# A change to a kernel

A Trainium2 kernel in Tile. Each change is traced through the code before it is run; then its result is given, and at the end why.

## The inputs

From the reference program:

~~~python
D_MODEL = 1024
BATCH = 1
SEQ = 2048
DEPTH = 1
CHUNK = 64
D_MIX = D_MODEL
D_MLSTM = D_MIX // 2
D_S5 = D_MIX - D_MLSTM
MLSTM_HEADS = 4
MLSTM_HEAD_DIM = D_MLSTM // MLSTM_HEADS
CONV_WIDTH = 4
S5_GROUP = 16
S5_GROUPS = D_S5 // S5_GROUP
S5_STATE = 64
PLE_DIM = 256
N_EXPERT_GROUPS = 4
EXPERTS_PER_GROUP = 8
N_EXPERTS = N_EXPERT_GROUPS * EXPERTS_PER_GROUP
TOP_K = 2
D_EXPERT = D_MODEL // 2
MOE_BLOCK = 128
D_IN = 3 * D_MLSTM + 2 * MLSTM_HEADS + D_S5
DEEPNORM_ALPHA = (2 * DEPTH) ** 0.25
DEEPNORM_BETA = (8 * DEPTH) ** -0.25
EPS = 1e-5
kernel_name = 'hybrid_mlstm_s5_hmoe_deepnorm'
_first_inputs = setup_inputs
_narrow_inputs = setup_inputs
~~~

The reference program's inputs, by name, type and shape:

~~~text
x: float32 [1, 2048, 1024]
p: float32 [1, 1, 2048, 256]
w_in: float32 [1, 1024, 2056]
conv_w: float32 [1, 4, 512]
conv_b: float32 [1, 512]
w_q: float32 [1, 4, 128, 128]
w_k: float32 [1, 4, 128, 128]
b_i: float32 [1, 4]
b_f: float32 [1, 4]
mh_g: float32 [1, 512]
lam_re: float32 [1, 32, 64]
lam_im: float32 [1, 32, 64]
log_dt: float32 [1, 32]
b_re: float32 [1, 32, 64, 16]
b_im: float32 [1, 32, 64, 16]
c_re: float32 [1, 32, 16, 64]
c_im: float32 [1, 32, 16, 64]
d_skip: float32 [1, 32, 16]
w_glu: float32 [1, 512, 512]
b_glu: float32 [1, 512]
s5_g: float32 [1, 512]
w_out: float32 [1, 1024, 1024]
ln1_g: float32 [1, 1024]
ln1_b: float32 [1, 1024]
w_grp: float32 [1, 1024, 4]
b_grp: float32 [1, 4]
w_rt: float32 [1, 1024, 32]
b_rt: float32 [1, 32]
w_eg: float32 [1, 32, 1024, 512]
w_eu: float32 [1, 32, 1024, 512]
w_ed: float32 [1, 32, 512, 1024]
ln2_g: float32 [1, 1024]
ln2_b: float32 [1, 1024]
w_pg: float32 [1, 1024, 1024]
b_pg: float32 [1, 1024]
w_pp: float32 [1, 256, 1024]
ple_g: float32 [1, 1024]
~~~

## The kernel

This version passes the check below. Parts that the changes do not touch are left out, as marked.

~~~python
from contextlib import ExitStack
import concourse.bass as bass
import concourse.tile as tile
from concourse import mybir
from concourse._compat import with_exitstack
F32 = mybir.dt.float32
F32R = mybir.dt.float32r
BF16 = mybir.dt.bfloat16
FP16 = mybir.dt.float16
I32 = mybir.dt.int32
AF = mybir.ActivationFunctionType
OP = mybir.AluOpType
AX = mybir.AxisListType
PSUM = bass.MemoryType.PSUM
DRAM = bass.MemoryType.DRAM
S = 2048
D = 1024
DM = 512
H = 4
DH = 128
NT = 16
E = 32
ALPHA = 2.0 ** 0.25
EPS = 1e-5
PI = 3.141592653589793
class K:
    pass
def psum(k, ctx, **bufs):
    k.pb = bufs
    k.psp = ctx.enter_context(k.tc.tile_pool(name="ps", bufs=1, reuse_waits="tile", space=PSUM))
def ptile(k, tag, shape):
    return k.psp.tile(shape, F32, name=tag, tag=tag, bufs=k.pb[tag])
def split(nc, k, hi, lo, src):
    return (nc.scalar.activation(hi, src, AF.Copy),
            nc.vector.tensor_tensor(lo, src, hi.bitcast(F32), OP.subtract))
def after(k, ctx, insts):
    for i in insts:
        ctx.enter_context(k.tc.issue_after(i.ins))
def mm3(nc, ps, l, r, start, stop):
    nc.tensor.matmul(ps, lhsT=l[0], rhs=r[0], start=start, stop=False)
    nc.tensor.matmul(ps, lhsT=l[0], rhs=r[1], start=False, stop=False)
    nc.tensor.matmul(ps, lhsT=l[1], rhs=r[0], start=False, stop=stop)
def bcast_row(ap, n, parts=128):
    return bass.AP(tensor=ap.tensor, offset=ap.offset, ap=[[0, parts], [1, n]])
# ... lines 45 to 50 stand in the diff
def weight_tile(k, shape, name):
    return k.sb.tile([128, 2] + shape, F32R, name=name, tag="W", bufs=NW)
def weight_units(k, src, kcs, n, per, raw, gain=None):
    nc = k.nc
    units = [weight_tile(k, [per, n], "wsp") for u in range(0, kcs, per)]
    m = max(1, 1024 // n)
    def emit():
        for c in range(0, kcs, m):
            r = raw([128, m, n])
            nc.sync.dma_start(r, src[:, c:c + m, :])
            for j in range(m):
                w = units[(c + j) // per]
# ... lines 63 to 65 left out
                else:
                    gc = gain[:, c + j:c + j + 1]
                    nc.scalar.activation(hi, r[:, j], AF.Copy, scale=gc)
                    nc.vector.scalar_tensor_tensor(lo, r[:, j], gc, hi.bitcast(F32), OP.mult, OP.subtract)
                yield
    def get(kc, a=0, b=n):
        w = units[kc // per]
        return w[:, 0, kc % per, a:b], w[:, 1, kc % per, a:b]
# ... lines 74 to 82 left out
def load_x(k, src, t):
    nc = k.nc
    raw = k.s5.tile([128, 8, 128], F32, name="xraw", tag="xrw", bufs=XR)
    nc.sync.dma_start(raw, src[t])
    xs = k.s5.tile([128, 2, 8, 128], F32R, name="xsp", tag="xs", bufs=2)
    split(nc, k, xs[:, 0], xs[:, 1], raw)
    return xs
def load_x3(k, ins, p, g, tag):
    nc = k.nc
    x = weight_tile(k, [8, 256], "x3")
    for a in range(2):
        raw = p.tile([128, 8, 128], F32, name=tag, tag=tag, bufs=XR if tag == "xrw" else 2)
        nc.sync.dma_start(raw, ins["xt"][2 * g + a])
        split(nc, k, x[:, 0, :, 128 * a:128 * a + 128], x[:, 1, :, 128 * a:128 * a + 128], raw)
    return x
def proj_tile(k, xs, getw, pieces):
    nc = k.nc
    out = []
    for a, b in pieces:
        ps = ptile(k, "mm", [128, 512])
        for kc in range(8):
            mm3(nc, ps[:, 0:b - a], (xs[:, 0, kc], xs[:, 1, kc]), getw(kc, a, b), kc == 0, kc == 7)
# ... lines 105 to 113 left out
def s5_prepare(k, ins):
    nc, sb = k.nc, k.s5
    v = nc.vector
    def small(name, n=16):
        return sb.tile([128, n], F32, name=name, bufs=1)
    prm = sb.tile([128, 3, 16], F32, name="s5prm", bufs=1)
    nc.scalar.dma_start(prm, ins["s5prm"])
    bre = sb.tile([128, 2, 16, 16], F32, name="s5b", bufs=1)
    nc.scalar.dma_start(bre, ins["s5b"])
    cre = k.s5c = sb.tile([128, 2, 16, 16], F32, name="s5c", bufs=1)
    nc.scalar.dma_start(cre, ins["s5c"])
    dcol = k.s5d = sb.tile([32, 16], F32, name="s5d", bufs=1)
    nc.scalar.dma_start(dcol, ins["s5d"])
    eye = k.s5eye = sb.tile([32, 16], F32, name="s5eye", bufs=1)
# ... lines 128 to 147 left out
    cs = sb.tile([128, 2, 16], F32, name="cs", bufs=1)
# ... lines 149 to 154 left out
    P = k.s5P = sb.tile([128, 2, 16, 17], F32, name="s5P", bufs=1)
    tmp = [sb.tile([128, 16, 8], F32, name=f"ptmp{i}", bufs=1) for i in range(4)]
# ... lines 157 to 167 left out
    for j in range(4):
        n = sb.tile([128, 2, 16], F32, name=f"cs{j}", bufs=1)
# ... lines 170 to 196 left out
    bb = k.s5bb = sb.tile([128, 2, 16, 16], F32, name="s5bb", bufs=1)
    t4 = [sb.tile([128, 16, 16], F32, name=f"btmp{i}", tag=f"s5tmp{i}", bufs=1) for i in range(4)]
    crb, cib = (a.unsqueeze(2).to_broadcast([128, 16, 16]) for a in (cr, ci))
    cmul(nc, v, bb[:, 0], bb[:, 1], crb, cib, bre[:, 0], bre[:, 1], t4)
    blk = k.s5blk = sb.tile([128, 2, 16, 32], F32, name="s5blk", bufs=1)
    v.memset(blk, 0.0)
    for g in range(2):
        pp = slice(64 * g, 64 * g + 64)
# ... lines 205 to 207 left out
    ph = k.s5ph = sb.tile([128, 2, 16, 128], F32, name="s5ph", bufs=1)
# ... lines 209 to 213 left out
    while n < 127:
        m = min(n, 127 - n)
        if n == 1:
            t = [sb.tile([128, 16, 64], F32, name=f"pht{i}", tag="T4", bufs=8) for i in range(4)]
# ... lines 218 to 223 left out
def s5_tables(k, q, T):
    nc, sb = k.nc, k.s5
    pr = slice(2 * q, 2 * q + 2)
    P, bb, cc = k.s5P, k.s5bb, k.s5c
    shp = [128, 2, 16, 16]
    wt = sb.tile([128, 2, 2, 256], F32, name="wt", tag="T4", bufs=8)
    tmp = [sb.tile([128, 2, 17, 16], F32, name=f"tmp{i}", tag=f"s5tmp{i}", bufs=1) for i in range(4)]
# ... lines 231 to 238 left out
    T.w = sb.tile([128, 2, 2, 2, 128], F32, name="w", tag="T4", bufs=8)
    for a in range(2):
        ps = ptile(k, "tr", [128, 2, 2, 128])
# ... lines 242 to 244 left out
        nc.scalar.activation(T.w[:, a], ps, AF.Copy)
        yield
    T.ca = sb.tile([128, 2, 2, 272], F32, name="ca", tag="T4", bufs=8)
# ... lines 248 to 250 left out
    gs = sb.tile([32, 2, 368], F32, name="gs", bufs=1)
    nc.vector.memset(gs[:, :, 0:112], 0.0)
    ps = ptile(k, "st", [128, 2, 256])
# ... lines 254 to 257 left out
    nc.scalar.activation(gs[:, :, 112:368], ps[0:32], AF.Copy)
# ... lines 259 to 264 left out
    T.tp = sb.tile([128, 2, 2, 256], F32, name="tp", tag="T4", bufs=8)
    base = k.gd[q]
    for kk in range(8):
        src = bass.AP(tensor=base.tensor, offset=base.offset + 16 * kk,
                      ap=[[368, 16], [16 * 368, 4], [1, 256]])
        nc.sync.dma_start(T.tp[16 * kk:16 * kk + 16].rearrange("p a g n -> p (a g) n"), src)
    yield
def s5_main(k, q, T):
    nc, sb = k.nc, k.s5
    v = nc.vector
    z = sb.tile([128, 16, 64], F32, name="z", tag="T4", bufs=8)
    nc.sync.dma_start(z, k.zd[:, :, 64 * q:64 * q + 64])
    yield
    zg = sb.tile([128, 4, 256], F32, name="zg", tag="T4", bufs=8)
    nc.scalar.activation(zg.rearrange("p g (t c) -> p g t c", c=16),
                         z.rearrange("p t (g c) -> p g t c", c=16), AF.Copy)
    yield
    u = sb.tile([128, 4, 2, 128], F32, name="u", tag="T4", bufs=8)
    for a in range(2):
        ps = ptile(k, "tr", [128, 2, 2, 128])
# ... lines 285 to 288 left out
        nc.scalar.activation(u[:, 2 * a:2 * a + 2], ps, AF.Copy)
        yield
    L = sb.tile([128, 2, 2, 128], F32, name="L", bufs=1)
    for a in range(2):
        ps = ptile(k, "st", [128, 2, 128])
# ... lines 294 to 301 left out
    t = [sb.tile([128, 2, 128], F32, name=f"t{i}", bufs=1) for i in range(4)]
    X = sb.tile([128, 2, 2, 128], F32, name="X", bufs=1)
# ... lines 304 to 310 left out
    Y = sb.tile([128, 2, 2, 128], F32, name="Y", bufs=1)
    for c in range(2):
        for a in range(2):
            v.tensor_tensor_scan(Y[:, c, a], k.s5r16[:, 2 * q + a:2 * q + a + 1].to_broadcast([128, 128]),
                                 X[:, c, a], 0.0, OP.mult, OP.add)
    yield
    S_ = sb.tile([128, 2, 2, 128], F32, name="S", bufs=1)
    v.memset(S_[:, :, :, 0:1], 0.0)
    n = 127
    v.tensor_tensor(t[0][:, :, 0:n], Y[:, 0, :, 0:n], ph[:, 0, :, 0:n], OP.mult)
    v.tensor_tensor(t[1][:, :, 0:n], Y[:, 1, :, 0:n], ph[:, 1, :, 0:n], OP.mult)
    v.tensor_tensor(t[2][:, :, 0:n], Y[:, 0, :, 0:n], ph[:, 1, :, 0:n], OP.mult)
# ... lines 323 to 327 left out
    ps = ptile(k, "yb", [128, 2, 2, 256])
# ... lines 329 to 364 left out
def phase1(k, ins):
    nc = k.nc
    with ExitStack() as ctx:
        psum(k, ctx, mm=2, tr=2, st=2, yb=1)
        k.s5 = ctx.enter_context(k.tc.tile_pool(name="s5", bufs=1, reuse_waits="tile"))
        def raw(s):
            return k.s5.tile(s, F32, name="wraw", tag="xrw", bufs=XR)
# ... lines 372 to 429 left out
def glu_stream(k, ins, p, raw):
# ... lines 431 to 436 left out
    def load(t):
        G[t] = p.tile([128, 512], F32, name="g", bufs=3)
        nc.sync.dma_start(G[t], k.gyd[128 * t:128 * t + 128])
    def tr(t):
        ps = ptile(k, "tr", [128, 4, 128])
        for c in range(4):
            nc.tensor.transpose(ps[:, c], G[t][:, 128 * c:128 * c + 128], k.ident)
        GT[t] = p.tile([128, 2, 4, 128], F32R, name="gt", bufs=2)
        split(nc, k, GT[t][:, 0], GT[t][:, 1], ps)
# ... lines 446 to 449 left out
    for t in range(NT):
# ... lines 451 to 455 left out
        ps = ptile(k, "mm", [128, 512])
# ... lines 457 to 461 left out
        nc.scalar.activation(zb, zb, AF.Tanh, scale=0.5)
        s2 = p.tile([128, 512], F32, name="s2", bufs=2)
        v.scalar_tensor_tensor(s2, zb, 1.0, G[t], OP.add, OP.mult)
        sq = p.tile([128, 2], F32, name="sq", bufs=2)
        nc.scalar.activation(zb, s2, AF.Square, accum_out=sq[:, 0:1])
# ... lines 467 to 469 left out
        nc.scalar.activation(s2, s2, AF.Copy, scale=sq[:, 1:2])
        nc.scalar.dma_start(k.ysd[128 * t:128 * t + 128], s2)
        yield
def gate_prep(k, ins, p):
# ... lines 474 to 480 left out
    ps = ptile(k, "tr", [128, 2, 128])
# ... lines 482 to 487 left out
    nc.scalar.activation(ea, ea, AF.Exp, scale=-1.0)
# ... lines 489 to 509 left out
    pr = ptile(k, "tr", [128, 2, 128])
# ... lines 511 to 522 left out
    pm = ptile(k, "tr", [128, 2, 128])
# ... lines 524 to 526 left out
    pm2 = ptile(k, "tr", [128, 2, 128])
# ... lines 528 to 532 left out
    nc.scalar.activation(bc, bc, AF.Exp, scale=-1.0)
    yield
    pt = ptile(k, "tr", [128, 2, 128])
# ... lines 536 to 540 left out
def mlstm_pass(k, ins):
    nc, v = k.nc, k.nc.vector
    with ExitStack() as ctx:
        psum(k, ctx, mm=4, tr=2, yb=1)
        gp = ctx.enter_context(k.tc.tile_pool(name="gl", bufs=1, reuse_waits="tile"))
        p = ctx.enter_context(k.tc.tile_pool(name="ml", bufs=1, reuse_waits="tile"))
# ... lines 547 to 554 left out
        for a, sc in ((0, 0.5), (1, 0.5 * DH ** -0.5)):
            r, sl = wqr[:, 4 * a:4 * a + 4], slice(4 * a, 4 * a + 4)
            nc.scalar.activation(wq[:, 0, sl], r, AF.Copy, scale=sc)
            v.scalar_tensor_tensor(wq[:, 1, sl], r, sc, wq[:, 0, sl].bitcast(F32), OP.mult, OP.subtract)
        X, UM, Q, KT = {}, {}, {}, {}
        k.mix = Mix(k, ins)
        def load(g):
            X[g] = load_x3(k, ins, p, g, "x3r")
# ... lines 563 to 569 left out
        def um(g):
            UM[g] = k.pre.tile([128, H, 259], F32, name="um", tag="xn", bufs=2)
# ... lines 572 to 576 left out
            for h in range(H):
                ps = ptile(k, "mm", [128, 512])
                for kc in range(8):
                    wh, wl = get_um(kc, 128 * h, 128 * h + 128)
                    mm3(nc, ps[:, 0:256], (wh, wl), (X[g][:, 0, kc], X[g][:, 1, kc]), kc == 0, kc == 7)
                nc.scalar.activation(UM[g][:, h, 3:259], ps[:, 0:256], AF.Copy)
# ... lines 583 to 588 left out
            nc.scalar.activation(c2, acc, AF.Tanh, scale=0.5)
# ... lines 590 to 593 left out
        def qk(g):
# ... lines 595 to 597 left out
            for h in range(H):
                ps = ptile(k, "mm", [128, 2, 256])
                for a in range(2):
                    mm3(nc, ps[:, a], (wq[:, 0, 4 * a + h], wq[:, 1, 4 * a + h]),
                        (cs[:, 0, h], cs[:, 1, h]), True, True)
                nc.scalar.activation(qk_[:, :, h], ps, AF.Copy)
                yield
        def chunk(j):
# ... lines 606 to 614 left out
            nc.sync.dma_start(MB, bass.AP(tensor=m.tensor, offset=m.offset, ap=[[0, 128], [128, 4], [1, 128]]))
# ... lines 616 to 620 left out
            for h in range(H):
                nc.scalar.activation(IB[:, h], MB[:, h], AF.Exp, scale=-1.0, bias=k.mprev[:, 4 * j + h:4 * j + h + 1])
            for h in range(H):
                nc.scalar.activation(Dm[:, h], Dm[:, h], AF.Exp, scale=-1.0, bias=k.gcol[:, 4 * j + h:4 * j + h + 1])
            psS = ptile(k, "tr", [128, H, 128])
            for h in range(H):
                nc.tensor.matmul(psS[:, h], lhsT=kT[:, h], rhs=qT[:, h], start=True, stop=True)
            psK = ptile(k, "tr", [128, H, 128])
# ... lines 629 to 636 left out
            for h in range(H):
                nc.scalar.activation(kn[:, h], psK[:, h], AF.Copy, scale=Dm[:, h, 127:128])
# ... lines 639 to 641 left out
            psA = ptile(k, "yb", [128, H, 256])
# ... lines 643 to 655 left out
            for a in (0, 2):
                psC = ptile(k, "mm", [128, 2, 256])
# ... lines 658 to 669 left out
            v.tensor_scalar(d4[:, 2], d4[:, 2], 4 * EPS, None, OP.add)
            nc.gpsimd.tensor_tensor(d4[:, 3], d4[:, 2], k.mhalf[:, 0:4], OP.pow)
# ... lines 672 to 675 left out
            for h in range(H):
                nc.scalar.activation(y[:, h], t1[:, h], AF.Identity, scale=d4[:, 4, h:h + 1], bias=d4[:, 5, h:h + 1])
            nc.scalar.dma_start(k.ymd[t0:t0 + 128], y.rearrange("p h d -> p (h d)"))
            yield
        def raw(s):
            return p.tile(s, F32, name="wraw", tag="x3r", bufs=2)
        load(1)
        glu = glu_stream(k, ins, gp, raw)
        gate = gate_prep(k, ins, p)
        step(gate, 2)
        for _ in um(0):
            step(gate)
        um1 = um(1)
        for _ in range(4):
            step(um1)
            step(gate)
        drain(gate)
# ... lines 693 to 705 left out
        for g in range(8):
            if g + 2 < 8:
                load(g + 2)
            qs = qk(g + 1) if g + 1 < 8 else none
            us = um(g + 2) if g + 2 < 8 else none
            if g == 6:
                k.get_out, ld = weight_units(k, ins["w_out"], 8, 1024, 2, raw, k.gain)
            for i in range(6):
# ... lines 714 to 733 left out
                if g == 7 and i in MTI:
                    k.mix.tr(MTI.index(i))
            if g == 6:
                k.mix.load(0)
                k.mix.load(1)
            drain(qs)
        drain(ld)
        drain(glu)
def bcast_tile(k, p, src, n, name):
# ... lines 743 to 749 stand in the diff
        v.bn_stats(st[:, i], r[:, 512 * i:512 * i + 512])
    m = p.tile([128, 5], F32, name="lnm", bufs=2)
    v.bn_aggr(m[:, 0:2], st)
    v.tensor_scalar(m[:, 2:3], m[:, 1:2], EPS, None, OP.add)
# ... lines 754 to 760 stand in the diff
    k.lg = p.tile([128, NT, 36], F32, name="lg")
    k.oh = p.tile([128, 2, NT, E], BF16, name="oh")
    c = p.tile([128, 876], F32, name="rconst")
    nc.sync.dma_start(c, ins["c_route"])
    at = 0
    for n, w in (("rc", 76), ("tokid", NT), ("b128", 16), ("keep", 512), ("iota", 128), ("tri", 128)):
        setattr(k, n, c[:, at:at + w])
# ... lines 768 to 776 left out
class Mix:
    def __init__(self, k, ins):
        self.k, self.ins = k, ins
        self.M, self.MT, self.XN = {}, {}, {}
    def load(self, t):
        k, nc = self.k, self.k.nc
        m = self.M[t] = k.pre.tile([128, 1024], F32, name="mix", tag="mix", bufs=2)
        nc.sync.dma_start(m[:, 0:512], k.ymd[128 * t:128 * t + 128])
        nc.sync.dma_start(m[:, 512:1024], k.ysd[128 * t:128 * t + 128])
        self.XN[t] = k.pre.tile([128, 1024], F32, name="xn", tag="xn", bufs=2)
        nc.sync.dma_start(self.XN[t], self.ins["x"][128 * t:128 * t + 128])
    def tr(self, t):
        k = self.k
        mt = self.MT[t] = k.pre.tile([128, 2, 8, 128], F32R, name="mt", tag="mt", bufs=2)
        transpose8(k, self.M[t], mt)
def out_pass(k, ins):
    nc, v = k.nc, k.nc.vector
    with ExitStack() as ctx:
        psum(k, ctx, mm=4, tr=3, st=1)
        p = ctx.enter_context(k.tc.tile_pool(name="op", bufs=1, reuse_waits="tile"))
        get_w = k.get_out
        mix = k.mix
        MT, XN, X1 = mix.MT, mix.XN, {}
        R, XT, LT = {}, {}, {}
        def proj(t, a):
            if a == 0:
                R[t] = p.tile([128, 1024], F32, name="r", tag="r", bufs=2)
            sl = slice(512 * a, 512 * a + 512)
            ps = ptile(k, "mm", [128, 512])
            for kc in range(8):
                mm3(nc, ps, (MT[t][:, 0, kc], MT[t][:, 1, kc]), get_w(kc, 512 * a, 512 * a + 512), kc == 0, kc == 7)
            v.scalar_tensor_tensor(R[t][:, sl], XN[t][:, sl], ALPHA, ps, OP.mult, OP.add)
            if a == 1:
                X1[t] = p.tile([128, 1024], F32, name="x1", tag="x1", bufs=2)
                layer_norm(k, p, R[t], g1, b1, X1[t])
                nc.sync.dma_start(k.x1d[128 * t:128 * t + 128], X1[t])
        def xtr(t):
            XT[t] = p.tile([128, 8, 128], F32, name="x1T", tag="x1T", bufs=2)
            for a in range(2):
                ps = ptile(k, "tr", [128, 4, 128])
                for c in range(4):
                    nc.tensor.transpose(ps[:, c], X1[t][:, 512 * a + 128 * c:512 * a + 128 * c + 128], k.ident)
                nc.scalar.activation(XT[t][:, 4 * a:4 * a + 4], ps, AF.Copy)
        def logits(t):
            ps = ptile(k, "st", [128, 512])
            for kc in range(8):
                nc.tensor.matmul(ps[0:36, 0:128], lhsT=wr[:, kc], rhs=XT[t][:, kc], start=kc == 0, stop=kc == 7)
            LT[t] = p.tile([36, 128], F32, name="lgT", bufs=6)
            nc.scalar.activation(LT[t], ps[0:36, 0:128], AF.Identity, bias=br)
        def router(a):
            ps = ptile(k, "st", [128, 4, 128])
# ... lines 828 to 838 left out
        for t in range(NT):
            if t + 1 < NT and t + 1 >= len(MTI):
                mix.tr(t + 1)
# ... lines 842 to 847 left out
            if t + 2 < NT:
                mix.load(t + 2)
# ... lines 850 to 859 left out
        def raw(s):
            n[0] += 1
            return p.tile(s, F32, name="eraw", tag=("x1", "x1T")[n[0] % 2], bufs=2)
        dispatch(k, ins, ple, raw)
def route(k, p, a, b):
# ... lines 865 to 872 left out
    def first(vals, top, w, m, name):
# ... lines 874 to 890 left out
    og = first(e, me, w4, 4, "g")
# ... lines 892 to 900 left out
    o1 = first(ei, m1, w8, 8, "a")
    v.scalar_tensor_tensor(ei, o1, -3.0e38, ei, OP.mult, OP.add)
    red(m2, ei, OP.max)
    o2 = first(ei, m2, w8, 8, "b")
# ... lines 905 to 908 left out
    v.tensor_tensor(k.ew[:, 0, a:b], me, m1, OP.mult)
    v.tensor_tensor(k.ew[:, 1, a:b], k.ew[:, 0, a:b], m2, OP.mult)
# ... lines 911 to 918 left out
NB = NSTAT + NOVF
def dispatch(k, ins, ple, raw):
    nc, v = k.nc, k.nc.vector
    with ExitStack() as ctx:
        p = ctx.enter_context(k.tc.tile_pool(name="dp", bufs=1, reuse_waits="tile"))
# ... lines 924 to 928 left out
        psT = ptile(k, "tr", [128, 512])
        nc.tensor.matmul(psT, lhsT=k.onesb, rhs=flat, start=True, stop=True)
        psL = ptile(k, "tr", [128, 512])
# ... lines 932 to 940 left out
        pst = ptile(k, "st", [128, 512])
        nc.tensor.transpose(pst[0:E, 0:128], key, k.ident)
        kc = t("kc", E, 1)
        v.tensor_copy(kc, pst[0:E, 0:1])
        lt = t("lt", E, E, dt=BF16)
        v.tensor_scalar(lt, key[0:E], kc, None, OP.is_lt)
        gt = t("gt", E, E)
        v.tensor_scalar(gt, key[0:E], kc, None, OP.is_gt)
        pc = t("pc", E, 1)
        v.tensor_reduce(pc, gt, AX.X, OP.add)
        psp = ptile(k, "st", [128, 512])
# ... lines 952 to 954 left out
        pse = ptile(k, "st", [128, 512])
        nc.tensor.matmul(pse[0:1, 0:E], lhsT=k.ecol, rhs=ohp, start=True, stop=True)
        v.tensor_copy(k.eid[:, 0:E], pse[0:1, 0:E])
        k.moe = Experts(k, ins)
# ... lines 959 to 980 left out
        pso = ptile(k, "st", [128, 512])
# ... lines 982 to 988 left out
        psv = ptile(k, "st", [128, 512])
        nc.tensor.matmul(psv[0:1, 0:E], lhsT=k.ecol, rhs=m1, start=True, stop=True)
        v.tensor_copy(k.eid[:, E:2 * E], psv[0:1, 0:E])
        k.moe.early(2, raw, True)
# ... lines 993 to 1012 left out
        v.tensor_copy(k.dest, de)
        gi = t("gi", 128, 2, NT, dt=I32)
        v.tensor_scalar(gi, k.dest, 7, None, OP.logical_shift_right)
# ... lines 1016 to 1018 left out
        psi = ptile(k, "tr", [128, 512])
# ... lines 1020 to 1029 left out
        with ExitStack() as after_idx:
            after(k, after_idx, [k.idx_done])
            k.moe.early(2, raw, False)
EUNITS = [("g", 0), ("g", 1), ("u", 0), ("u", 1), ("d", 0), ("d", 1)]
RING, RAW = 7, 5
def expert_src(k, ins, reg, name, half):
    w = ins["w_e" + name][bass.ds(reg, 1)]
    if half < 2:
        m = 256 if name == "d" else 512
        w = w[:, m * half:m * half + m]
    return w.rearrange("o (k p) n -> p (o k) n", p=128)
def unit_shape(name):
    return [128, 2, 1024] if name == "d" else [128, 4, 512]
def unit_raw(k, name):
    return k.hp.tile(unit_shape(name), F32, name="eraw", tag="R", bufs=RAW)
def unit_tile(k, name, first):
    s = unit_shape(name)
    if first:
        return weight_tile(k, s[1:], "ew")
    return k.hp.tile([128, 2] + s[1:], F32R, name="ew", tag="H", bufs=RING - NW)
def whole_tile(k, name, first):
    s = [128, 4, 1024] if name == "d" else [128, 8, 512]
    if first:
        return k.sb.tile(s, F32, name="ew", tag="W", bufs=NW)
    return k.hp.tile(s, F32, name="ew", tag="H", bufs=RING - NW)
def unit_split(k, w, raw, pool=False):
    nc = k.nc
    h = nc.scalar.activation(w[:, 0], raw, AF.Copy)
    eng = nc.gpsimd if pool else nc.vector
    return h, eng.tensor_tensor(w[:, 1], raw, w[:, 0].bitcast(F32), OP.subtract)
def unit(k, name, src, first=True):
    raw = unit_raw(k, name)
    k.nc.sync.dma_start(raw, src)
    w = unit_tile(k, name, first)
    unit_split(k, w, raw)
    return w
def early_unit(k, name, src, raw, pool=False):
    w = unit_tile(k, name, True)
    m = 1 if name == "d" else 2
    for h in range(2):
        r = raw([128, m] + unit_shape(name)[2:])
        k.nc.sync.dma_start(r, src[:, m * h:m * h + m])
        unit_split(k, w[:, :, m * h:m * h + m], r, pool)
    return w
def unit_get(units, name, kc, a, b):
    per = 2 if name == "d" else 4
    w = units[name, kc // per]
    return w[:, 0, kc % per, a:b], w[:, 1, kc % per, a:b]
def whole_get(units, name, kc, a, b):
    if (name, 2) in units:
        return units[name, 2][:, kc, a:b]
    per = 2 if name == "d" else 4
    return units["raw", name, kc // per][:, kc % per, a:b]
class Block:
    def __init__(self, k, idx, units, dst):
        self.k, self.idx, self.units, self.dst = k, idx, units, dst
        self.pair = len(units) == 2
    def gather(self, tag="xg"):
        k = self.k
        self.x = k.mp.tile([128, 1024], F32, name="xg", tag=tag, bufs=2)
        return k.nc.gpsimd.indirect_dma_start(out=self.x, out_offset=None, in_=k.x1d,
                                              in_offset=bass.IndirectOffsetOnAxis(ap=self.idx, axis=0))
    def tr(self):
        k = self.k
        if self.pair:
            self.xt = k.mp.tile([128, 8, 128], F32, name="xt", tag="xt", bufs=2)
        else:
            self.xt = k.mp.tile([128, 2, 8, 128], F32R, name="xt", tag="xt", bufs=2)
        return transpose8(k, self.x, self.xt, self.pair)
    def mm(self, ps, x, name, kc, a, start, stop):
        mm = self.k.nc.tensor.matmul
        if self.pair:
            for j, u in enumerate(self.units):
                sl = slice(64 * j, 64 * j + 64)
                mm(ps[sl], lhsT=x[:, kc, sl], rhs=whole_get(u, name, kc, a, a + 512), start=start, stop=stop)
        else:
            w = unit_get(self.units[0], name, kc, a, a + 512)
            for i, (l, r) in enumerate(((0, 0), (0, 1), (1, 0))):
                mm(ps, lhsT=x[:, l, kc], rhs=w[r], start=start and i == 0, stop=stop and i == 2)
    def up(self, name):
        k = self.k
        ps = ptile(k, "mm", [128, 512])
        for kc in range(8):
            self.mm(ps, self.xt, name, kc, 0, kc == 0, kc == 7)
            if kc == 3:
                yield
        if name == "g":
            self.h = k.mp.tile([128, 512], F32, name="h", bufs=4)
# ... lines 1118 to 1120 left out
    def ht(self):
        k = self.k
        ps = ptile(k, "tr", [128, 4, 128])
        for c in range(4):
            k.nc.tensor.transpose(ps[:, c], self.h[:, 128 * c:128 * c + 128], k.ident)
        if self.pair:
            self.hT = k.mp.tile([128, 4, 128], F32, name="hT", tag="hT", bufs=2)
            k.nc.scalar.activation(self.hT, ps, AF.Copy)
        else:
            self.hT = k.mp.tile([128, 2, 4, 128], F32R, name="hT", tag="hT", bufs=2)
            split(k.nc, k, self.hT[:, 0], self.hT[:, 1], ps)
    def down(self):
        k = self.k
        y = k.mp.tile([128, 1024], F32, name="y", tag="y", bufs=2)
        for a in range(2):
            ps = ptile(k, "yo", [128, 512])
            for kc in range(4):
                self.mm(ps, self.hT, "d", kc, 512 * a, kc == 0, kc == 3)
            k.nc.scalar.activation(y[:, 512 * a:512 * a + 512], ps, AF.Copy)
# ... lines 1140 to 1142 left out
def transpose8(k, x, xt, plain=False):
    for a in range(2):
        ps = ptile(k, "tr", [128, 4, 128])
        for c in range(4):
            k.nc.tensor.transpose(ps[:, c], x[:, 512 * a + 128 * c:512 * a + 128 * c + 128], k.ident)
        if plain:
            k.nc.scalar.activation(xt[:, 4 * a:4 * a + 4], ps, AF.Copy)
        else:
            last = split(k.nc, k, xt[:, 0, 4 * a:4 * a + 4], xt[:, 1, 4 * a:4 * a + 4], ps)
    return None if plain else last
def overflow(k, ins):
    nc = k.nc
    n = nc.values_load(k.nov[0:1, 0:1], min_val=0, max_val=NOVF)
    rows = k.yb.rearrange("(g p) n -> g p n", p=128)
    with k.tc.For_i(0, n, 1) as i:
        reg = nc.sync.value_load(k.eid[0:1, bass.ds(i + E, 1)], min_val=0, max_val=E - 1)
        ic = k.mp.tile([128, 1], I32, name="ic")
        nc.vector.tensor_copy(ic, k.idx[:, bass.ds(i + NSTAT, 1)])
        units = {}
        b = Block(k, ic, [units], rows[bass.ds(i + NSTAT, 1)].rearrange("o p n -> p (o n)"))
        b.gather("y")
        b.tr()
        for name in "gud":
            for half in range(2):
                units[name, half] = unit(k, name, expert_src(k, ins, reg, name, half), False)
            if name == "d":
                b.ht()
                drain(b.down())
            else:
                drain(b.up(name))
def ple_pass(k, ins, p):
    nc = k.nc
    w = early_unit(k, "d", ins["w_pp"], lambda s: k.pre.tile(s, F32, name="pr", tag="mix", bufs=2))
    P = {}
    def load(g):
        r = k.pre.tile([128, 4, 2, 128], F32, name="pr", tag="mix", bufs=2)
        nc.sync.dma_start(r, ins["pt"][4 * g:4 * g + 4].rearrange("t p k n -> p t k n"))
        P[g] = k.pre.tile([128, 2, 4, 2, 128], F32R, name="pt", tag="mt", bufs=2)
        split(nc, k, P[g][:, 0], P[g][:, 1], r)
    load(0)
    load(1)
    yield
    for t in range(NT):
        o = (p, k.pre)[t % 2].tile([128, 1024], F32, name="po", tag=("r", "xn")[t % 2], bufs=2)
        g, j = t // 4, t % 4
        for i in range(2):
            ps = ptile(k, "mm", [128, 512])
            sl = slice(512 * i, 512 * i + 512)
            for kc in range(2):
                mm3(nc, ps, (P[g][:, 0, j, kc], P[g][:, 1, j, kc]), (w[:, 0, kc, sl], w[:, 1, kc, sl]),
                    kc == 0, kc == 1)
            nc.scalar.activation(o[:, sl], ps, AF.Copy)
        nc.scalar.dma_start(k.pled[128 * t:128 * t + 128], o)
        if j == 3 and g + 2 < 4:
            load(g + 2)
# ... lines 1198 to 1226 left out
class Experts:
    def __init__(self, k, ins):
        self.k, self.ins = k, ins
        gs = interleave(groups())
        self.units = [{} for _ in range(E)]
        self.blocks, self.seq, self.items, self.halves, late = {}, [], [], {}, []
        for n, (es, bl, row) in enumerate(gs):
            for i, b in enumerate(bl):
                g = row + i
                self.blocks[n, i] = Block(k, k.idx[:, g:g + 1], [self.units[p] for p in b],
                                          k.yb[128 * g:128 * g + 128])
            ups, downs = group_items(n, bl)
            self.items += ups[:1] + late + ups[1:]
            late = downs
            if len(bl) > 1:
                self.items += downs
                late = []
            whole = [2] if len(bl) == 1 and len(es) == 2 else [0, 1]
            self.halves.update((p, whole) for p in es)
            self.seq += [(p, r, h) for r in "gud" for h in whole for p in es]
        self.items += late
        self.need = [[(p, r, h) for p in gs[n][1][b] for h in self.halves[p]] for r, n, b in self.items]
        self.raws, self.ready, self.regs = {}, set(), {}
        self.free, self.slot = [True] * NW + [False] * (RING - NW), {}
    def take(self, u):
        self.slot[u] = self.free.pop(0)
        return self.slot[u]
    def reg(self, p):
        if p not in self.regs:
            self.regs[p] = self.k.nc.sync.value_load(self.k.eid[0:1, p:p + 1], min_val=0, max_val=E - 1)
        return self.regs[p]
    def early(self, n, raw, pool):
        for _ in range(n):
            p, r, h = u = self.seq[len(self.ready)]
            self.raws[u] = None
            self.units[p][r, h] = early_unit(self.k, r, expert_src(self.k, self.ins, self.reg(p), r, h), raw, pool)
            self.ready.add(u)
            assert self.take(u)
    def issue(self, mark=False):
        nc = self.k.nc
        p, r, h = u = self.seq[len(self.raws)]
        if h == 2:
            self.raws[u] = None
            return
        raw = self.raws[u] = self.units[p]["raw", r, h] = unit_raw(self.k, r)
        if mark:
            nc.gpsimd.memset(raw[:, 0, 0:1], 0.0)
        nc.sync.dma_start(raw, expert_src(self.k, self.ins, self.reg(p), r, h))
    def wstep(self):
        n = len(self.ready)
        if n == len(self.seq) or not self.free:
            return
        p, r, h = u = self.seq[n]
        if u not in self.raws:
            self.issue()
        if h == 2:
            w = self.units[p][r, h] = whole_tile(self.k, r, self.take(u))
            self.k.nc.sync.dma_start(w, expert_src(self.k, self.ins, self.reg(p), r, h))
        else:
            w = self.units[p][r, h] = unit_tile(self.k, r, self.take(u))
            unit_split(self.k, w, self.raws[u], n % 4 == 3)
        self.ready.add(u)
        while len(self.raws) < min(len(self.seq), n + 1 + RAW):
            self.issue()
    def run(self):
        k, items, need, blocks = self.k, self.items, self.need, self.blocks
        last = {u: i for i, us in enumerate(need) for u in us}
        xorder = [(n, b) for r, n, b in items if r == "g"]
        gathered = transposed = xlive = hlive = 0
        pend = []
        def xstep():
            nonlocal gathered, transposed, xlive
            while transposed < gathered and xlive < 2:
                blocks[xorder[transposed]].tr()
                transposed += 1
                xlive += 1
            while gathered < len(xorder) and gathered < transposed + 2:
                blocks[xorder[gathered]].gather()
                gathered += 1
        def hstep():
            nonlocal hlive
            if pend and hlive < 2:
                pend.pop(0).ht()
                hlive += 1
        g = [blocks[xorder[j]].gather() for j in range(2)][1]
        gathered = 2
        with ExitStack() as ctx:
            after(k, ctx, [g])
            for _ in range(RAW):
                self.issue(True)
        x0 = blocks[xorder[0]].tr()
        transposed = xlive = 1
        ctx = ExitStack()
        after(k, ctx, x0)
        for i, (r, n, b) in enumerate(items):
            blk = blocks[n, b]
            if i:
                xstep()
            if i == 2:
                ctx.close()
# ... lines 1327 to 1335 left out
            drain(m)
            if r == "u":
                pend.append(blk)
                xlive -= 1
            elif r == "d":
                hlive -= 1
            for u in need[i]:
# ... lines 1343 to 1414 stand in the diff
    k.nc, k.tc = nc, tc
    with ExitStack() as ctx:
        k.const = ctx.enter_context(tc.tile_pool(name="const", bufs=1, reuse_waits="tile"))
        k.dr = ctx.enter_context(tc.tile_pool(name="dr", bufs=1, reuse_waits="tile", space=DRAM))
        k.ident = k.const.tile([128, 128], F32, name="ident")
        nc.scalar.dma_start(k.ident, ins["c_ident"])
        k.gain = k.const.tile([128, 8], F32, name="gain")
# ... lines 1422 to 1428 left out
        with ExitStack() as c1:
            k.sb = c1.enter_context(tc.tile_pool(name="sb", bufs=1, reuse_waits="tile"))
# ... lines 1431 to 1434 left out
            k.mhalf = k.const.tile([128, 16], F32, name="mhalf")
            nc.vector.memset(k.mhalf, -0.5)
            k.yb = k.dr.tile([NB * 128, D], F32, name="yb")
            zero = k.const.tile([128, 1, 128], F32, name="zero")
            nc.vector.memset(zero, 0.0)
            def fill():
                for g in range(NOVF):
                    r = k.yb[128 * (NSTAT + g):128 * (NSTAT + g) + 128]
# ... lines 1443 to 1446 left out
            cpre = ExitStack()
            k.pre = cpre.enter_context(tc.tile_pool(name="pre", bufs=1, reuse_waits="tile"))
            mlstm_pass(k, ins)
            k.pled = k.dr.tile([S, D], F32, name="pled")
            k.x1d = k.dr.tile([S, D], F32, name="x1d")
            cst = k.const
            k.ew = cst.tile([128, 2, NT], F32, name="ew")
            k.dest = cst.tile([128, 2, NT], I32, name="dest")
            k.idx = cst.tile([128, NB], I32, name="idx")
            k.eid = cst.tile([1, 2 * E], I32, name="eid")
            k.nov = cst.tile([1, 1], I32, name="nov")
            out_pass(k, ins)
            cpre.close()
            k.hp = c1.enter_context(tc.tile_pool(name="hp", bufs=1, reuse_waits="tile"))
            with ExitStack() as c3:
# ... lines 1462 to 1470 stand in the diff
    import numpy as np
    c = np.ascontiguousarray
    x = d["x"][0]
    w_in = d["w_in"][0]
    def kp(w):
        return c(w.reshape(-1, 128, w.shape[-1]).transpose(1, 0, 2))
    a = {}
    xt = x.T.reshape(8, 128, NT, 128)
    a["xt"] = c(xt.transpose(2, 1, 0, 3))
    a["xp"] = c(x.reshape(128, 16, 8, 128).transpose(1, 3, 2, 0))
# ... lines 1481 to 1484 left out
    def pl(m):
        return m.reshape(16, 128, *m.shape[2:]).swapaxes(0, 1)
    a["s5prm"] = c(np.stack([pl(d["lam_re"][0]), pl(d["lam_im"][0]),
                             pl(np.repeat(d["log_dt"][0][:, None], 64, 1))], 1))
    a["s5b"] = c(np.stack([pl(d["b_re"][0]), pl(d["b_im"][0])], 1))
    a["s5c"] = c(np.stack([pl(d[n][0].transpose(0, 2, 1)) for n in ("c_re", "c_im")], 1))
# ... lines 1491 to 1512 left out
    a["w_pg"], a["w_pp"] = kp(d["w_pg"][0]), kp(d["w_pp"][0])
# ... lines 1514 to 1516 left out
    a["fin"] = c(np.concatenate([d["ln2_g"], d["ln2_b"], d["b_pg"], d["ple_g"]], 1))
# ... lines 1518 to 1520 left out
_INS = ["x", "p", "w_in", "conv_w", "conv_b", "w_q", "w_k", "b_i", "b_f", "mh_g", "lam_re", "lam_im", "log_dt",
        "b_re", "b_im", "c_re", "c_im", "d_skip", "w_glu", "b_glu", "s5_g", "w_out", "ln1_g", "ln1_b",
        "w_grp", "b_grp", "w_rt", "b_rt", "w_eg", "w_eu", "w_ed", "ln2_g", "ln2_b", "w_pg", "b_pg", "w_pp", "ple_g"]
# ... lines 1524 to 1529 left out
    ins = {n[3:]: nc.dram_tensor(n, a.shape, mybir.dt.from_np(a.dtype), kind="ExternalInput").ap()
           for n, a in arrays.items()}
# ... lines 1532 to 1536 left out
~~~

## The check

Each version is built for the chip and then run in the instruction-level simulator with its race detector on. The run must end, and the outputs must be finite and agree with the reference within bounds. A version can fail by a data race, a semaphore race, a deadlock, NaN or inf, wrong values, a read of memory that it has not written, or a refusal by the build. The simulator fills memory that was never written with NaN and refuses most reads of bytes that still belong to an earlier tile. Tile gives a tile its slot at its first write; tiles of one tag take their slots in the order in which the code first writes them, while other ready work may be reordered; a deadlock over slots is found when the kernel is built.

## Change 1, to the kernel above

~~~diff
--- before.py
+++ after.py
@@ -45,6 +45,7 @@
 NW = 5
 XR = 3
 US = (3, 2, 0, 0, 0, 0)
+LEAD, FQ, FXN, FPL, FX2 = 2, 2, 2, 2, 3
 LDN, MTI = 2, (0,)
 QS = (0, 2, 2, 0, 0, 0)
 GLU0, GLUA, GLUB, S5N = 2, 10, 30, 7
@@ -743,7 +744,7 @@
     t = p.tile([128, n], F32, name=name)
     k.nc.scalar.dma_start(t, bcast_row(src, n))
     return t
-def layer_norm(k, p, r, g, b, out):
+def layer_norm(k, p, r, g, b, out, quick=False):
     nc, v = k.nc, k.nc.vector
     st = p.tile([128, 2, 6], F32, name="lnst", bufs=2)
     for i in range(2):
@@ -754,7 +755,7 @@
     nc.gpsimd.tensor_tensor(m[:, 3:4], m[:, 2:3], k.mhalf[:, 0:1], OP.pow)
     v.scalar_tensor_tensor(m[:, 4:5], m[:, 0:1], -1.0, m[:, 3:4], OP.mult, OP.mult)
     nc.scalar.activation(r, r, AF.Identity, scale=m[:, 3:4], bias=m[:, 4:5])
-    nc.gpsimd.tensor_tensor(r, r, g, OP.mult)
+    (v if quick else nc.gpsimd).tensor_tensor(r, r, g, OP.mult)
     v.tensor_tensor(out, r, b, OP.add)
 def route_consts(k, ins, p):
     nc = k.nc
@@ -1343,72 +1344,91 @@
                 if last[u] == i:
                     self.free.append(self.slot[u])
             self.wstep()
-def final_load(k, ins):
-    k.wpg = [unit(k, "d", ins["w_pg"][:, 2 * u:2 * u + 2]) for u in range(4)]
-    k.fin = k.sb.tile([128, 4, 1024], F32, name="c_fin", tag="W", bufs=NW)
-    k.nc.scalar.dma_start(k.fin.rearrange("p a n -> p (a n)"), bcast_row(ins["fin"], 4096))
-def final(k, ins, out):
-    nc, v = k.nc, k.nc.vector
-    with ExitStack() as ctx:
-        psum(k, ctx, mm=4, tr=4)
-        p = ctx.enter_context(k.tc.tile_pool(name="fin", bufs=1, reuse_waits="tile"))
-        W = k.wpg
-        g2, b2, bp, gp = (k.fin[:, i] for i in range(4))
-        Y, XN, PL, X2, XT = {}, {}, {}, {}, {}
-        def load(t):
-            yy = k.hp.tile([128, 2, 1024], F32, name="yy", tag="R", bufs=RAW)
-            Y[t] = [yy[:, 0], yy[:, 1]]
-            for i in range(2):
-                y = Y[t][i]
-                nc.gpsimd.indirect_dma_start(out=y, out_offset=None, in_=k.yb,
-                                             in_offset=bass.IndirectOffsetOnAxis(ap=k.dest[:, i, t:t + 1], axis=0))
-            XN[t] = p.tile([128, 1024], F32, name="xn", bufs=2)
-            nc.sync.dma_start(XN[t], k.x1d[128 * t:128 * t + 128])
-        def ln(t):
-            y0, y1 = Y[t]
-            nc.scalar.activation(y0, y0, AF.Copy, scale=k.ew[:, 0, t:t + 1])
-            v.scalar_tensor_tensor(y0, y1, k.ew[:, 1, t:t + 1], y0, OP.mult, OP.add)
-            v.scalar_tensor_tensor(y0, XN[t], ALPHA, y0, OP.mult, OP.add)
-            X2[t] = p.tile([128, 1024], F32, name="x2", tag="x2", bufs=3)
-            layer_norm(k, p, y0, g2, b2, X2[t])
-        def tr(t):
-            XT[t] = k.hp.tile([128, 2, 8, 128], F32R, name="xt2", tag="H", bufs=RING - NW)
-            transpose8(k, X2[t], XT[t])
-        def gate(t):
-            pl = p.tile([128, 1024], F32, name="pl", bufs=2)
-            nc.sync.dma_start(pl, k.pled[128 * t:128 * t + 128])
-            gt = p.tile([128, 1024], F32, name="gt", tag="gt", bufs=2)
-            sq = p.tile([128, 2], F32, name="sq", bufs=2)
-            nc.scalar.activation(gt, pl, AF.Square, accum_out=sq[:, 0:1])
-            v.tensor_scalar(sq[:, 0:1], sq[:, 0:1], 1.0 / 1024, EPS, OP.mult, OP.add)
-            nc.gpsimd.tensor_tensor(sq[:, 1:2], sq[:, 0:1], k.mhalf[:, 0:1], OP.pow)
-            nc.gpsimd.tensor_tensor(pl, pl, gp, OP.mult)
-            for a in range(2):
-                ps = ptile(k, "mm", [128, 512])
-                for kc in range(8):
-                    w = W[kc // 2]
+class Final:
+    def __init__(self, k, ins):
+        self.k, self.ins = k, ins
+        self.XN, self.PL = {}, {}
+        k.fin = k.sb.tile([128, 4, 1024], F32, name="c_fin", tag="W", bufs=NW)
+        k.nc.scalar.dma_start(k.fin.rearrange("p a n -> p (a n)"), bcast_row(ins["fin"], 4096))
+        self.W = [unit(k, "d", ins["w_pg"][:, 2 * u:2 * u + 2]) for u in range(4)]
+        for t in range(2):
+            r = k.hp.tile([128, 2, 1024], F32, name="xp", tag="R", bufs=RAW)
+            self.rows(t, r[:, 0], r[:, 1])
+    def rows(self, t, xn, pl):
+        k, nc = self.k, self.k.nc
+        self.XN[t], self.PL[t] = xn, pl
+        nc.sync.dma_start(xn, k.x1d[128 * t:128 * t + 128])
+        nc.sync.dma_start(pl, k.pled[128 * t:128 * t + 128])
+    def run(self, out):
+        k, nc, v = self.k, self.k.nc, self.k.nc.vector
+        W = self.W
+        with ExitStack() as ctx:
+            psum(k, ctx, mm=4, tr=4)
+            p = ctx.enter_context(k.tc.tile_pool(name="fin", bufs=1, reuse_waits="tile"))
+            g2, b2, bp, gp = (k.fin[:, i] for i in range(4))
+            Y, X2, XT = {}, {}, {}
+            def load(t):
+                yy = k.hp.tile([128, 2, 1024], F32, name="yy", tag="R", bufs=RAW)
+                Y[t] = [yy[:, 0], yy[:, 1]]
+                for i in range(2):
+                    nc.gpsimd.indirect_dma_start(out=Y[t][i], out_offset=None, in_=k.yb,
+                                                 in_offset=bass.IndirectOffsetOnAxis(ap=k.dest[:, i, t:t + 1], axis=0))
+                if t > 1:
+                    self.rows(t, p.tile([128, 1024], F32, name="xn", bufs=FXN), p.tile([128, 1024], F32, name="pl", bufs=FPL))
+            def ln(t):
+                y0, y1 = Y[t]
+                if t < FQ:
+                    xn = self.XN[t]
+                    nc.scalar.activation(xn, xn, AF.Copy, scale=ALPHA)
+                    v.scalar_tensor_tensor(y0, y0, k.ew[:, 0, t:t + 1], xn, OP.mult, OP.add)
+                    v.scalar_tensor_tensor(y0, y1, k.ew[:, 1, t:t + 1], y0, OP.mult, OP.add)
+                else:
+                    nc.scalar.activation(y0, y0, AF.Copy, scale=k.ew[:, 0, t:t + 1])
+                    v.scalar_tensor_tensor(y0, y1, k.ew[:, 1, t:t + 1], y0, OP.mult, OP.add)
+                    v.scalar_tensor_tensor(y0, self.XN[t], ALPHA, y0, OP.mult, OP.add)
+                X2[t] = p.tile([128, 1024], F32, name="x2", tag="x2", bufs=FX2)
+                layer_norm(k, p, y0, g2, b2, X2[t], t < FQ)
+            def tr(t):
+                XT[t] = k.hp.tile([128, 2, 8, 128], F32R, name="xt2", tag="H", bufs=RING - NW)
+                transpose8(k, X2[t], XT[t])
+            def gate(t):
+                pl = self.PL[t]
+                gt = p.tile([128, 1024], F32, name="gt", tag="gt", bufs=2)
+                sq = p.tile([128, 2], F32, name="sq", bufs=2)
+                nc.scalar.activation(gt, pl, AF.Square, accum_out=sq[:, 0:1])
+                v.tensor_scalar(sq[:, 0:1], sq[:, 0:1], 1.0 / 1024, EPS, OP.mult, OP.add)
+                nc.gpsimd.tensor_tensor(sq[:, 1:2], sq[:, 0:1], k.mhalf[:, 0:1], OP.pow)
+                nc.gpsimd.tensor_tensor(pl, pl, gp, OP.mult)
+                def close(sl):
+                    nc.scalar.activation(gt[:, sl], gt[:, sl], AF.Sigmoid)
+                    v.scalar_tensor_tensor(gt[:, sl], pl[:, sl], sq[:, 1:2], gt[:, sl], OP.mult, OP.mult)
+                    v.tensor_tensor(gt[:, sl], gt[:, sl], X2[t][:, sl], OP.add)
+                    nc.sync.dma_start(out[128 * t:128 * t + 128, sl], gt[:, sl])
+                for a in range(2):
+                    ps = ptile(k, "mm", [128, 512])
                     sl = slice(512 * a, 512 * a + 512)
-                    mm3(nc, ps, (XT[t][:, 0, kc], XT[t][:, 1, kc]), (w[:, 0, kc % 2, sl], w[:, 1, kc % 2, sl]),
-                        kc == 0, kc == 7)
-                v.tensor_tensor(gt[:, sl], ps, bp[:, sl], OP.add)
-            nc.scalar.activation(gt, gt, AF.Sigmoid)
-            v.scalar_tensor_tensor(gt, pl, sq[:, 1:2], gt, OP.mult, OP.mult)
-            v.tensor_tensor(gt, gt, X2[t], OP.add)
-            nc.sync.dma_start(out[128 * t:128 * t + 128], gt)
-        load(0)
-        load(1)
-        load(2)
-        ln(0)
-        ln(1)
-        tr(0)
-        for t in range(NT):
-            if t + 3 < NT:
-                load(t + 3)
-            if t + 1 < NT:
-                tr(t + 1)
-            if t + 2 < NT:
-                ln(t + 2)
-            gate(t)
+                    for kc in range(8):
+                        w = W[kc // 2]
+                        mm3(nc, ps, (XT[t][:, 0, kc], XT[t][:, 1, kc]), (w[:, 0, kc % 2, sl], w[:, 1, kc % 2, sl]),
+                            kc == 0, kc == 7)
+                    v.tensor_tensor(gt[:, sl], ps, bp[:, sl], OP.add)
+                    if t == NT - 1:
+                        close(sl)
+                if t < NT - 1:
+                    close(slice(0, 1024))
+            for t in range(LEAD + 1):
+                load(t)
+            for t in range(LEAD):
+                ln(t)
+            tr(0)
+            for t in range(NT):
+                if t + LEAD + 1 < NT:
+                    load(t + LEAD + 1)
+                if t + 1 < NT:
+                    tr(t + 1)
+                if t + LEAD < NT:
+                    ln(t + LEAD)
+                gate(t)
 def build(tc, ins, outs, dbg=()):
     nc = tc.nc
     k = K()
@@ -1462,9 +1482,9 @@
                 k.mp = c3.enter_context(tc.tile_pool(name="mp", bufs=1, reuse_waits="tile"))
                 psum(k, c3, mm=3, tr=3, yo=2)
                 k.moe.run()
-                final_load(k, ins)
+                fin = Final(k, ins)
                 overflow(k, ins)
-            final(k, ins, outs["out"])
+            fin.run(outs["out"])
         for name in dbg:
             nc.sync.dma_start(outs["d_" + name], getattr(k, name))
 def layout(d):
~~~

### Trace

1. The hunks, in order.
- Hunk 1: constants LEAD=2, FQ=2, FXN=2, FPL=2, FX2=3.
- Hunks 2 and 3: `layer_norm` gains `quick`, which moves `tensor_tensor(r, r, g, OP.mult)` from GpSimd to VectorE.
- Hunk 4: `final_load` and `final` become class `Final`. `c_fin` (tag "W") is now written before the four `w_pg` units. Two new tiles "xp" [128,2,1024] in tag "R" (RAW=5) take x1d and pled rows for t=0,1. The "pl" load moves from `gate(t)` into `load(t)`. `ln` gets a second form for t<2. The last tile closes in two halves. Tags touched: W, R, H, xn, pl, x2, gt, sq; PSUM mm, tr.
- Hunk 5: `fin = Final(k, ins)` stands before `overflow`, and `fin.run` stands after it.

2. Tag "W", NW=5. `Final.__init__` makes `c_fin` and four `unit(k, "d", ...)` with first=True, so five tiles live to the end of `run`. That is exactly five slots. `overflow` calls `unit(..., False)`, which takes tag "H", so no sixth W tile is asked for. Each of the five waits only on a release by an expert tile, and `moe.run()` is traced wholly before. The new order among the five forms no cycle.

3. Tag "R", RAW=5, each slot 8192 bytes per partition. The "xp" tile is 2×1024×4 = 8192, the same as `unit_shape("d")`, so the pool does not grow. The write order is four eraw tiles in `__init__`, each freed after `unit_split`, then xp0 and xp1, then six eraw tiles per trip of the `For_i` in `overflow`, then yy0, yy1 and onward. Do xp0 and xp1 starve the loop? They hold two slots across it and leave three. Each loop eraw is freed by its own split, which needs an H slot (two of them), and those are freed by `b.up` and `b.down`. Three R slots suffice by count. How the builder treats a tag with tiles live across a dynamic loop is not shown, so nothing rests on it.

4. Tag "R" in `run`. xp0 is last read in `gate(0)` through `self.PL[0]`, and xp1 in `gate(1)`. load(0), load(1) and load(2) take yy0, yy1 and yy2, which makes five live with xp0 and xp1. ln(0) frees yy0 and ln(1) frees yy1, at the `v.tensor_tensor(out, r, b, OP.add)` line. At t=0, load(3) takes a freed slot. At t=1, load(4) takes the other one, or yy2's. Every release is traced before the load that needs it, so the count holds at five.

5. Writers of the moved reads. `k.x1d` is written in `out_pass` by `nc.sync.dma_start(k.x1d[...], X1[t])`, and `k.pled` in `ple_pass` by `nc.scalar.dma_start(k.pled[...], o)`. Both are DRAM pool tiles traced before `Final`, so Tile tracks the dependency. The in-place `activation(xn, xn, AF.Copy, scale=ALPHA)` alters only the SBUF copy. For t<2 the sum is ew0·y0 + ALPHA·xn + ew1·y1, the same as the other branch. Both halves of xp are filled by `rows`.

6. Tag "xn", bufs=2, for t≥2. xn(t) is written in load(t) and last read in ln(t). The trace order is xn2 (prologue), xn3 at loop t=0 before ln(2), and xn4 at t=1 after ln(2) has been traced. At t=7, load(10) comes after ln(8), with xn9 live. Two slots are enough.

7. Tag "pl", bufs=FPL=2. pl(t) is now written in load(t) and last read in `gate(t)` by `v.scalar_tensor_tensor(gt[:, sl], pl[:, sl], ...)`. By hand:
- Prologue: load(2) writes pl2 into slot A.
- t=0: load(3) writes pl3 into slot B; then tr(1), ln(2), gate(0).
- t=1: load(4) asks for pl4. pl2 is read in gate(2), traced one trip later. Both slots are held.
- t=2: load(5) asks for pl5 before gate(2) is traced.
- t=7: load(10) asks for pl10 while pl7, pl8 and pl9 are, in trace order, not yet consumed.
- t=12: the last load, pl15.
In trace order four tiles are live against two slots. The question is whether this is a cycle, or only a delay that reordering absorbs.

8. The test for a cycle. The DMA into pl4 must wait for the release of pl2, at the end of gate(2). gate(2) needs the following:
- pl2, already loaded;
- X2[2] from ln(2), which needs yy2, xn2 and an x2 slot (bufs=3; x2_0, x2_1, x2_2 fit);
- XT[2] from tr(2), in an H slot freed by gate(0);
- a gt slot and an sq slot freed by gate(0), whose output DMA is on `nc.sync`;
- mm and tr banks freed by earlier gates and transposes.
None of these is a data or slot dependency on pl4. The one link is the sync queue. In trace order the DMA into pl4 stands there before the output DMA of gate(1), and after that of gate(0). gate(2) reuses gate(0)'s gt slot, so even in strict order pl4 clears.

9. The next tile is tighter. pl5 waits for gate(3). gate(3) needs a gt slot, held by gt1 or gt2. In trace order the sync queue runs pl4, out(1), xn5, pl5, out(2). gt1 is freed by out(1), which stands before pl5 and behind pl4, and pl4 clears by step 8. gate(3) also needs X2[3], from xn3 and yy3 and an x2 slot freed in gate(0), and XT[3], in the H slot of XT[1]. All of these precede. In general pl(t+3) waits on gate(t+1), which needs out(t−1) and xn(t+1), both traced before load(t+3) on sync. At t=12, pl15 waits on gate(13), which needs out(11), traced at trip 11. No cycle forms, even with the sync queue in trace order. Only the prefetch is shortened. xn(t+4), queued behind pl(t+3), serves ln(t+4), and gate(t+1) does not need it. In strict VectorE order ln(t+3) precedes gate(t+1); it needs xn(t+3), which `rows` issues before pl(t+3), so that link closes too.

10. ScalarE and GpSimd order. gate(t) opens with Square on pl(t), which waits on gate(t−2), earlier on every engine. The gathers of load(t+3) on GpSimd need an R slot freed by ln(t+1) or earlier, traced before them.

11. The last tile. `close(sl)` for a=0 touches gt[:, 0:512] after the bias add has overwritten the Square scratch there. The half 512:1024 is overwritten at a=1 before its own close. The output DMA `out[1920:2048, sl]` has contiguous 2 KiB rows. The quick path multiplies two SBUF operands that both start at partition 0, which is legal on VectorE. Pool sizes in "fin" are unchanged, and PSUM stays at 4+4 banks.

12. Weighing. Steps 2 to 6 close by count. The shortage in "pl" looked like a slot deadlock, but steps 8 to 10 find no cycle. The riskiest new access is the DMA into pl(t+3). It is closed by `rows` issuing `dma_start(xn, ...)` before `dma_start(pl, ...)`, and by out(t−1) preceding it. The remaining risk is a build-time slot deadlock from the two R slots held across the `For_i`, or from the scheduler's handling of the delayed pl writes. The forecast is a pass.

Verdict before the run: it passes the check (chance of passing: 66 in 100).

### Result

The version deadlocked.

~~~text
DeadlockException: Deadlock detected!
Tile eraw_15104 (needed by I-15062, BassTileLoopBlock from kernel.py::1158) is waiting for a slot of tag 'R' of pool 'hp' (bufs=5); only 2 of that tag's slots are held (by xp_15042, xp_15045), but this control-flow block can't start until as many are free as its body uses.
If the tiles on a line above must be live at the same time, raise bufs= for their tag or give some of them another tag.
  line 1553, in kernel: with tile.TileContext(nc) as tc:
~~~

## Trying a fix

The message says that the `For_i` of `overflow` (I-15062) cannot start: its `eraw_15104` wants tag 'R' of pool 'hp', where xp_15042 and xp_15045 hold 2 of 5 slots. The body calls `unit(..., False)` six times, and each call takes a raw in "R". A block starts only when its body's slots are free, here all five, but three are. Step 3 counted three slots as enough. The line `r = k.hp.tile([128, 2, 1024], F32, name="xp", tag="R", bufs=RAW)` set it off: its tiles are read only in `run`, after the loop. Either the rows or the loop's raws must leave "R". Moving the raws to `k.mp` tag "xt", whose two slots hold 8192 bytes, keeps the early loads. "H" shows no such holder, and the loop body takes nothing from "W".

~~~diff
--- before.py
+++ after.py
@@ -1060,5 +1060,8 @@
     return h, eng.tensor_tensor(w[:, 1], raw, w[:, 0].bitcast(F32), OP.subtract)
 def unit(k, name, src, first=True):
-    raw = unit_raw(k, name)
+    if first:
+        raw = unit_raw(k, name)
+    else:
+        raw = k.mp.tile(unit_shape(name), F32, name="eraw", tag="xt", bufs=2)
     k.nc.sync.dma_start(raw, src)
     w = unit_tile(k, name, first)
~~~

The loop body then takes nothing from "R". Both "xt" slots are free once the experts finish. Inside, `b.tr()` holds one slot until `b.up("u")` ends, and the six raws pass through the other, each released by its split; the splits wait only on "H" tiles released by earlier matmuls. Raw and `xt` both fit 8192 bytes, so no pool grows. The remaining risks are the builder's handling of the shared tag and a fault in `run` that this deadlock hid, such as "pl". Chance of passing: 84 in 100.

The patched version passed the check.

The run confirms that the loop starts once its raws leave "R"; it was not made on a chip. The patch cures the fault and keeps the early loads, but leaves the loop's raws two slots, which they share with `xt`, in place of five. "Either the rows or the loop's raws must leave" is too strict: the message also offers a larger `bufs=`, and the xp tiles could be first written after the loop. No number is printed, so "here all five" is inferred. "the splits wait only on" omits each raw's DMA, and "the six raws pass through the other" fails for the "d" raws: both slots can serve them after `up("u")`.

## Why change 1 failed

The rule comes from the message: a control-flow block "can't start until as many are free as its body uses". The slots must be free before the block begins. Tiles of the body can still follow one another in a slot: the patched body writes seven tiles in "xt", which has two slots, and it passed. The message does not print the number required. The run shows that three free slots fall short, and a tag of five cannot offer more than five.

Before the change, `final_load` left in "R" only eraw tiles that `unit_split` frees, so all five slots could be free when the loop began.

On a chip. The build stops while the instructions are being ordered, so no program exists and nothing reaches a chip.

The trace in hindsight. Step 3 reached the place and closed it wrongly: "They hold two slots across it and leave three... Three R slots suffice by count." It let the tiles of a `For_i` body rotate through whatever slots are free, as in an unrolled loop. It then said of the builder's handling that "nothing rests on it", though the forecast did rest on it.

The step had its own count of six "R" tiles in the body. Step 12 named the two held slots as a remaining risk, yet ranked "the DMA into pl(t+3)" as the riskiest access. Its sentence "Steps 2 to 6 close by count" is false for step 3.

The deciding steps about "pl", 8 to 10, hold in their conclusion: the patched version keeps FPL=2 and the same `run`, and it passed, so there is no cycle.

To carry over. When a change makes a tile live across a `For_i` whose body allocates from the same tag but does not use that tile, compare the number of slots of that tag that the body uses with bufs minus the slots held by such tiles, because the block does not start until as many slots are free as its body uses. That number is not always the count of the body's tiles, which may exceed bufs; it can be at most bufs.
